# A change to a kernel

A Trainium2 kernel in Tile for eight cores. Each change is traced through the code before it is run; then its result is given, and at the end why.

## The inputs

From the reference program:

~~~python
D_MODEL = 1024
BATCH = 1
SEQ = 1024
DEPTH = 1
CHUNK = 64
N_META = 16
N_HEADS = 8
HEAD_DIM = 64
V_HEAD_DIM = 2 * HEAD_DIM
ATT_QK = N_HEADS * 2 * HEAD_DIM
ATT_V = N_HEADS * V_HEAD_DIM
CONV_CH = D_MODEL
CONV_K = 31
D_FF = 2816
FFN_CONV_K = 3
QB = 128
NEG_INF = -1e30
IN_COLS = 2 * ATT_QK + ATT_V + 2 * CONV_CH + 2 * D_MODEL
kernel_name = "hybrid_diffattn_conformer_conv_stream_block"
_drawn_inputs = setup_float32
def setup_float32(seed: int = 0) -> dict:
    key = jax.random.key(0)
    ks = jax.random.split(key, 24)
    f32 = jnp.float32
    nrm = lambda k, shape, scale: (jax.random.normal(k, shape, f32) * scale)
    gain = lambda k, shape: 1.0 + 0.05 * jax.random.normal(k, shape, f32)
    L = DEPTH
    return {
        "x": nrm(ks[0], (BATCH, SEQ, D_MODEL), 1.0),
        "meta_tokens": nrm(ks[1], (N_META, D_MODEL), 0.5),
        "norm_mix_w": gain(ks[2], (L, D_MODEL)),
        "w_in": nrm(ks[3], (L, D_MODEL, IN_COLS), D_MODEL ** -0.5),
        "lambda_q1": nrm(ks[4], (L, HEAD_DIM), 0.1),
        "lambda_k1": nrm(ks[5], (L, HEAD_DIM), 0.1),
        "lambda_q2": nrm(ks[6], (L, HEAD_DIM), 0.1),
        "lambda_k2": nrm(ks[7], (L, HEAD_DIM), 0.1),
        "subln_w": gain(ks[8], (L, V_HEAD_DIM)),
        "conv_dw_w": nrm(ks[9], (L, CONV_K, CONV_CH), CONV_K ** -0.5),
        "conv_dw_b": nrm(ks[10], (L, CONV_CH), 0.02),
        "conv_ln_w": gain(ks[11], (L, CONV_CH)),
        "conv_ln_b": nrm(ks[12], (L, CONV_CH), 0.02),
        "w_conv_out": nrm(ks[13], (L, CONV_CH, D_MODEL), CONV_CH ** -0.5),
        "w_out": nrm(ks[14], (L, D_MODEL, D_MODEL), D_MODEL ** -0.5),
        "norm_ffn_w": gain(ks[15], (L, D_MODEL)),
        "w_up": nrm(ks[16], (L, D_MODEL, 2 * D_FF), D_MODEL ** -0.5),
        "ffn_dw_w": nrm(ks[17], (L, FFN_CONV_K, 2 * D_FF), FFN_CONV_K ** -0.5),
        "ffn_dw_b": nrm(ks[18], (L, 2 * D_FF), 0.02),
        "w_down": nrm(ks[19], (L, D_FF, D_MODEL), D_FF ** -0.5),
        "norm_final_w": gain(ks[20], (D_MODEL,)),
    }
def setup_float32(seed=0):
    import zlib
    import numpy as np
    out = dict(_drawn_inputs(seed))
    spreads = {}
    factors = {'lambda_k1': 4.194,
     'lambda_q2': 4.465,
     'conv_dw_b': 4.839,
     'conv_ln_w': 2.966,
     'conv_ln_b': 8.0,
     'ffn_dw_b': 4.263,
     'subln_w': 3.628,
     'norm_ffn_w': 2.941}
    for name, (base, spread) in spreads.items():
        noise = np.random.default_rng([zlib.crc32(name.encode()), seed]).standard_normal(out[name].shape)
        drawn = base * np.exp(spread * noise) if base else spread * noise
        out[name] = __import__('jax').numpy.asarray(drawn.astype(out[name].dtype))
    for name, factor in factors.items():
        out[name] = (out[name] * factor).astype(out[name].dtype)
    return out
def setup_inputs():
    return {k: jnp.asarray(v).astype(jnp.bfloat16) for k, v in setup_float32(0).items()}
~~~

## The kernel

This version passes the check below.

~~~python
import concourse.bass as bass
import concourse.tile as tile
from concourse import mybir
from concourse.libnrt import PhysicalAddress, get_dma_mask_from_physical, logical_to_physical_core_id
from concourse.masks import make_identity
BF = mybir.dt.bfloat16
F32 = mybir.dt.float32
ACT = mybir.ActivationFunctionType
ALU = mybir.AluOpType
AX = mybir.AxisListType
GROUPS = [list(range(8))]
NP = 1040
CHUNKS = [(0, 400), (400, 784), (784, 1040)]
SEC = {"q": 0, "k": 1, "v": 2, "ga": 3, "gb": 4, "gatt": 5, "gconv": 6}
def input_shard_spec():
    ax = ("core_a", "core_b", "hbm")
    return {
        "conv_dw_w": (None, None, ax),
        "conv_dw_b": (None, ax),
    }
def kernel(tc, ins, outs):
    nc = tc.nc
    V, S, G, T, SY = nc.vector, nc.scalar, nc.gpsimd, nc.tensor, nc.sync
    x = ins["x"]
    out = outs[0]
    pid = SY.partition_id()
    from contextlib import ExitStack
    with ExitStack() as es:
        arena = es.enter_context(tc.tile_pool(name="arena", bufs=1))
        const = es.enter_context(tc.tile_pool(name="const", bufs=1))
        work = es.enter_context(tc.tile_pool(name="work", bufs=1))
        small = es.enter_context(tc.tile_pool(name="small", bufs=6))
        att_es = ExitStack()
        dram = es.enter_context(tc.tile_pool(name="dram", bufs=1, space=bass.MemoryType.DRAM))
        rot = att_es.enter_context(tc.tile_pool(name="rot", bufs=2))
        att = att_es.enter_context(tc.tile_pool(name="att", bufs=1))
        psum_es = ExitStack()
        pb = psum_es.enter_context(tc.tile_pool(name="pb", bufs=2, space=bass.MemoryType.PSUM))
        pa_ = psum_es.enter_context(tc.tile_pool(name="pa_", bufs=2, space=bass.MemoryType.PSUM))
        po_ = psum_es.enter_context(tc.tile_pool(name="po_", bufs=1, space=bass.MemoryType.PSUM))
        pf_ = psum_es.enter_context(tc.tile_pool(name="pf_", bufs=1, space=bass.MemoryType.PSUM))
        def psa(shape, dt, name):
            return pa_.tile(shape, dt, name=name, tag="a")
        def pso(shape, dt, name):
            return po_.tile(shape, dt, name=name, tag="o")
        def psf(shape, dt, name):
            return pf_.tile(shape, dt, name=name, tag="f")
        w_co = arena.tile([128, 8, 1024], BF, name="w_co", offset=0)
        w_o = arena.tile([128, 8, 1024], BF, name="w_o", offset=16384)
        nTh = [arena.tile([128, 8, 4, 128], BF, name=f"nT{h}", offset=90112 + 8192 * h) for h in range(2)]
        nTm = arena.tile([128, 8, 16], BF, name="nTm", offset=106496)
        wi = {}
        for n, s in SEC.items():
            wi[n] = arena.tile([128, 8, 128], BF, name=f"wi_{n}", offset=106752 + 2048 * s)
        XOFF = 32768
        U4OFF = 121088
        ident = const.tile([128, 128], BF, name="ident")
        make_identity(nc, ident[:])
        ones_inv = const.tile([128, 128], BF, name="ones_inv")
        V.memset(ones_inv[:], 1.0 / 1024)
        identf = const.tile([128, 128], F32, name="identf")
        V.tensor_copy(identf[:], ident[:])
        onesf = const.tile([128, 128], F32, name="onesf")
        V.memset(onesf[:], 1.0)
        onesb = const.tile([128, 128], BF, name="onesb")
        V.memset(onesb[:], 1.0)
        eps6 = const.tile([128, 1], F32, name="eps6")
        V.memset(eps6[:], 1e-6)
        warm = const.tile([128, 1], F32, name="warm")
        S.activation(warm[:], eps6[:], ACT.Sqrt)
        mhalf = const.tile([128, 1], F32, name="mhalf")
        V.memset(mhalf[:], -0.5)
        def rpow(o, i, eps):
            n = o.shape[0]
            G.tensor_single_scalar(o, i, eps, ALU.add)
            G.tensor_tensor(o, o, mhalf[:n], ALU.pow)
        xl = work.tile([128, 1024], BF, name="xl", tag="xl")
        xm = arena.tile([16, 1024], BF, name="xm", offset=49152)
        vecm = const.tile([8, 128], BF, name="vecm")
        vec1 = const.tile([128, 128], BF, name="vec1")
        vec2 = const.tile([128, 128], BF, name="vec2")
        def rows(name, n):
            a = ins[name]
            a = a[0] if len(a.shape) == 2 else a
            return a.rearrange("(r c) -> r c", c=128)
        def load_wi(n):
            src = ins["w_in"][0].rearrange("(k p) c -> p k c", p=128)
            return SY.dma_start(wi[n][:], src[:, :, bass.ds(pid * 128 + SEC[n] * 1024, 128)])
        SY.dma_start(xl[:], x[0, bass.ds(pid * 128, 128), :])
        S.dma_start(xm[:], ins["meta_tokens"][:, :])
        S.dma_start(vecm[:], rows("norm_mix_w", 8))
        for n in ("gb", "ga", "k"):
            load_wi(n)
        V.memset(vec1[:], 0.0)
        V.memset(vec2[:], 0.0)
        cw = const.tile([8, 4, 128], BF, name="cw")
        V.memset(cw[:], 0.0)
        man = tc.manual_schedule(engines={mybir.EngineType.PE, mybir.EngineType.Activation, mybir.EngineType.DVE, mybir.EngineType.Pool})
        man.__enter__()
        VC1 = const.tile([128, 128], F32, name="VC1")
        VC2 = const.tile([128, 88], F32, name="VC2")
        upad = arena.tile([128, 1072], BF, name="upad", offset=129664)
        S1 = work.tile([128, 8, 2, 130], BF, name="S1")
        S2 = work.tile([128, 8, 130], BF, name="S2")
        kT = att.tile([128, NP], BF, name="kT")
        qT = att.tile([128, NP], BF, name="qT")
        sa = att.tile([128, NP], BF, name="sa")
        vx = att.tile([128, 9, 128], BF, name="vx")
        V.memset(upad[:, 0:30], 0.0)
        V.memset(upad[:, 1070:1072], 0.0)
        V.memset(vx[:, 8, :], 0.0)
        xT = work.tile([128, 8, 130], BF, name="xT")
        ssc = const.tile([128, 4], F32, name="ssc")
        mine = [arena.tile([128, 4, 128], BF, name=f"mine{h}", offset=XOFF + 1024 * h) for h in range(2)]
        wmix = const.tile([128, 8], F32, name="wmix")
        wb = lambda a, b, n: wmix[:, a:b].unsqueeze(2).to_broadcast([128, b - a, n])
        sqj = rot.tile([128, 1024], BF, name="sqj", tag="at")
        S.activation(sqj[:16], xm[:], ACT.Square, scale=1.0 / 32, accum_out=ssc[:16, 3:4])
        S.activation(ssc[:16, 3:4], ssc[:16, 3:4], ACT.Sqrt, bias=eps6[:16])
        pvm = psf([128, 8], BF, "pvm")
        T.transpose(pvm[:], vecm[:], ident[0:8, 0:8])
        V.tensor_copy(wmix[:], pvm[:])
        sqj = rot.tile([128, 1024], BF, name="sqj", tag="at")
        S.activation(sqj[:, 0:576], xl[:, 0:576], ACT.Square, scale=1.0 / 32, accum_out=ssc[:, 0:1])
        V.scalar_tensor_tensor(sqj[:, 576:1024], xl[:, 576:1024], 1.0 / 1024, xl[:, 576:1024], ALU.mult, ALU.mult,
                               accum_out=ssc[:, 1:2])
        V.tensor_single_scalar(ssc[:, 1:2], ssc[:, 1:2], 1e-6, ALU.add)
        S.activation(ssc[:, 2:3], ssc[:, 0:1], ACT.Sqrt, bias=ssc[:, 1:2])
        S.activation(warm[:], eps6[:], ACT.Tanh)
        V.reciprocal(ssc[:, 2:3], ssc[:, 2:3])
        ptl = pb.tile([128, 8, 128], BF, name="ptl", tag="s")
        for k in range(8):
            T.transpose(ptl[:, k, :], xl[:, 128 * k:128 * (k + 1)], ident[:])
        S.copy(xT[:, :, 2:130], ptl[:])
        xn = rot.tile([128, 1024], BF, name="xn")
        pt = pb.tile([128, 8, 128], BF, name="pt", tag="s")
        for h in range(2):
            V.tensor_scalar(xn[:, 512 * h:512 * h + 512], xl[:, 512 * h:512 * h + 512], ssc[:, 2:3], None, ALU.mult)
        for h in range(2):
            for k in range(4 * h, 4 * h + 4):
                T.transpose(pt[:, k, :], xn[:, 128 * k:128 * (k + 1)], ident[:])
            gate_in = V.tensor_tensor(mine[h][:], pt[:, 4 * h:4 * h + 4, :], wb(4 * h, 4 * h + 4, 128), ALU.mult)
        V.reciprocal(ssc[:16, 3:4], ssc[:16, 3:4])
        xnm = rot.tile([128, 1024], BF, name="xn")
        V.tensor_scalar(xnm[:16], xm[:], ssc[:16, 3:4], None, ALU.mult)
        pw = psf([128, 512], F32, "pw")
        for a in range(4):
            T.matmul(pw[:], ident[:], xl[:, 0:512], start=True, stop=True)
        ptm = psa([128, 8, 16], BF, "ptm")
        for k in range(8):
            T.transpose(ptm[:, k, :], xnm[:16, 128 * k:128 * (k + 1)], ident[:16, :16])
        for a in range(4):
            T.matmul(pw[:], ident[:], xl[:, 0:512], start=True, stop=True)
        V.tensor_tensor(nTm[:], ptm[:], wb(0, 8, 16), ALU.mult)
        with tc.collective(replica_groups=GROUPS, shared_outs=[nTh[0][:], nTh[1][:]], sems=2) as cc:
            incs = [cc.remote_dma_broadcast_einops(nTh[h][:].rearrange("p r k f -> p r (k f)"),
                                                   mine[h][:].rearrange("p k f -> p (k f)"),
                                                   remote_sem=cc.sems[h], repeat="R p f -> S p R f") for h in range(2)]
            for h in range(2):
                cc.wait_inc(cc.sems[h], incs[h], acquire=[nTh[h][:]])
        def after_bcast(d):
            tc.add_manual_dep(d.ins, gate_in.ins.name,
                              mybir.DependencyInfo(mybir.DependencyClass.Sync, mybir.DependencyReason.DATA),
                              reason="after the gather has started")
        after_bcast(load_wi("q"))
        wsrc = ins["conv_dw_w"][0]
        SY.dma_start(cw[0:7], wsrc[0:28, :].rearrange("(s r) c -> s r c", r=4))
        SY.dma_start(cw[7:8, 0:3], wsrc[28:31, :].rearrange("(s r) c -> s r c", r=3))
        lam4 = const.tile([128, 4, 64], BF, name="lam4")
        for q, n in enumerate(["lambda_q1", "lambda_k1", "lambda_q2", "lambda_k2"]):
            SY.dma_start(lam4[:, q, :], ins[n][0:1, :].to_broadcast([128, 64]))
        SY.dma_start(vec1[8:16, :], rows("conv_ln_w", 8))
        SY.dma_start(vec1[16:24, :], rows("conv_ln_b", 8))
        SY.dma_start(vec1[24:32, :], rows("norm_ffn_w", 8))
        SY.dma_start(vec1[32:76, :], rows("ffn_dw_b", 44))
        SY.dma_start(vec1[76:77, :], ins["conv_dw_b"][:, :])
        subb = const.tile([128, 128], BF, name="subb")
        SY.dma_start(subb[:], ins["subln_w"][0:1, :].to_broadcast([128, 128]))
        SY.dma_start(vec1[80:124, :], ins["ffn_dw_w"][0, 0].rearrange("(r c) -> r c", c=128))
        SY.dma_start(vec2[0:44, :], ins["ffn_dw_w"][0, 1].rearrange("(r c) -> r c", c=128))
        last_vec = SY.dma_start(vec2[44:88, :], ins["ffn_dw_w"][0, 2].rearrange("(r c) -> r c", c=128))
        for n in ("v", "gconv", "gatt"):
            load_wi(n)
        hh = dram.tile([16, 1024], BF, name="hh")
        SY.dma_start(hh[0:2, :], ins["meta_tokens"][14:16, :])
        SY.dma_start(hh[2:16, :].rearrange("(s t) d -> s t d", t=2),
                    x[0].rearrange("(s t) d -> s t d", t=128)[0:7, 126:128, :])
        def pj(n, c, p, ks=range(8)):
            for k in ks:
                T.matmul(p.rearrange("p (n f) -> p n f", f=128), wi[n][:, k, :], nTh[k // 4][:, 4 * c:4 * c + 4, k % 4, :],
                         start=(k == 0), stop=(k == 7), skip_group_check=True)
        def pjm(n, p):
            for k in range(8):
                T.matmul(p, wi[n][:, k, :], nTm[:, k, :], start=(k == 0), stop=(k == 7), skip_group_check=True)
        th = rot.tile([128, 1024], BF, name="th", tag="xn")
        half = lambda c: slice(512 * c, 512 * c + 512)
        pg = {n: pb.tile([128, 1024], F32, name=f"pj_{n}", tag="s") for n in ("gb", "ga")}
        for n in ("gb", "ga"):
            for c in range(2):
                pj(n, c, pg[n][:, half(c)], range(4))
        pm = pso([128, 512], F32, "pm")
        pjm("gb", pm[:, 0:16])
        pjm("ga", pm[:, 16:32])
        pjm("k", pm[:, 32:48])
        thm = small.tile([128, 16], BF, name="thm")
        S.activation(thm[:], pm[:, 0:16], ACT.Tanh, scale=0.5)
        V.scalar_tensor_tensor(upad[:, 30:46], thm[:], 1.0, pm[:, 16:32], ALU.add, ALU.mult)
        V.tensor_copy(kT[:, 0:16], pm[:, 32:48])
        for n in ("gb", "ga"):
            for c in range(2):
                pj(n, c, pg[n][:, half(c)], range(4, 8))
            for c in range(2):
                if n == "gb":
                    S.activation(th[:, half(c)], pg[n][:, half(c)], ACT.Tanh, scale=0.5)
                else:
                    V.scalar_tensor_tensor(upad[:, 46 + 512 * c:558 + 512 * c], th[:, half(c)], 1.0, pg[n][:, half(c)],
                                           ALU.add, ALU.mult)
        U4 = arena.tile([128, 4, 1068], BF, name="U4", offset=U4OFF)
        for g in range(4):
            for r in range(4):
                last_u4 = SY.dma_start(U4[32 * r:32 * r + 32, g, :], upad[32 * g:32 * g + 32, r:r + 1068])
        xh = work.tile([2, 1024], BF, name="xh")
        SY.dma_start(xh[:], hh[bass.ds(pid * 2, 2), :])
        maskq = const.tile([128, 128], BF, name="maskq")
        maskk = const.tile([128, 64], BF, name="maskk")
        G.memset(maskq[:], 0.0)
        for m in range(2):
            G.memset(maskq[64 * m:64 * m + 1, 0:64], -1e30)
        G.memset(maskk[:], 1.0)
        for c in range(2):
            pk = psa([128, 512], F32, "pj_k")
            pj("k", c, pk[:])
            V.tensor_copy(kT[:, 16 + 512 * c:528 + 512 * c], pk[:])
        pv1 = psa([128, 128], BF, "pv1")
        T.transpose(pv1[:], vec1[:], ident[:])
        V.tensor_copy(VC1[:], pv1[:])
        pv2 = psf([128, 128], BF, "pv2")
        T.transpose(pv2[:], vec2[:], ident[:])
        V.tensor_copy(VC2[:], pv2[:, 0:88])
        lnh = const.tile([128, 16], F32, name="lnh")
        V.tensor_single_scalar(lnh[:], VC1[:, 8:24], 0.5, ALU.mult)
        subw = const.tile([128, 128], F32, name="subw")
        V.tensor_single_scalar(subw[:], subb[:], 0.8, ALU.mult)
        wffn = VC1[:, 24:32]
        bff = VC1[:, 32:76]
        cb = VC1[:, 76:77]
        fw = [VC1[:, 80:124], VC2[:, 0:44], VC2[:, 44:88]]
        lp = const.tile([128, 2, 64], F32, name="lp")
        V.tensor_tensor(lp[:], lam4[:, 0::2, :], lam4[:, 1::2, :], ALU.mult)
        ls = const.tile([128, 2], F32, name="ls")
        V.tensor_reduce(ls[:], lp[:], AX.X, ALU.add)
        le = const.tile([128, 2], F32, name="le")
        S.activation(le[:], ls[:], ACT.Exp)
        nlam = const.tile([128, 1], F32, name="nlam")
        V.tensor_scalar(nlam[:], le[:, 1:2], le[:, 0:1], -0.2, ALU.subtract, ALU.add)
        cw4 = const.tile([128, 4, 8], F32, name="cw4")
        pq = pb.tile([128, 1024], F32, name="pj_q", tag="s")
        pjm("q", pm[:, 48:64])
        S.activation(qT[:, 0:16], pm[:, 48:64], ACT.Copy, scale=0.125)
        for c in range(2):
            pj("q", c, pq[:, half(c)])
        S.activation(qT[:, 528:1040], pq[:, half(1)], ACT.Copy, scale=0.125)
        S.activation(qT[:, 16:528], pq[:, half(0)], ACT.Copy, scale=0.125)
        pc = psa([128, 4, 8], BF, "pc")
        cwg = const.tile([8, 4, 4, 32], BF, name="cwg")
        V.tensor_copy(cwg[:], cw[:].rearrange("s r (g c) -> s g r c", g=4))
        for g in range(4):
            T.transpose(pc[:, g, :], cwg[:, g].rearrange("s r c -> s (r c)"), ident[0:8, 0:8])
        V.tensor_single_scalar(cw4[:], pc[:], 0.5, ALU.mult)
        m32 = const.tile([128, 32], BF, name="m32")
        V.tensor_copy(m32[0:32], ident[0:32, 0:32])
        for r in range(1, 4):
            V.tensor_copy(m32[32 * r:32 * r + 32], ident[32 * r:32 * r + 32, 32 * r:32 * r + 32])
        WC = const.tile([128, 32, 32], BF, name="WC")
        G.tensor_tensor(WC[:], m32[:].unsqueeze(1).to_broadcast([128, 32, 32]),
                        cw4[:].rearrange("p g s -> p (g s)").unsqueeze(2).to_broadcast([128, 32, 32]), ALU.mult)
        def halo_x():
            pt2 = psa([128, 8, 2], BF, "ptl2")
            for k in range(8):
                T.transpose(pt2[:, k, :], xh[:, 128 * k:128 * (k + 1)], ident[0:2, 0:2])
            S.copy(xT[:, :, 0:2], pt2[:])
        def windows(dst, c):
            t0, t1 = CHUNKS[c]
            lo = max(t0, 16)
            s0 = (lo - 16) // 128
            n = (t1 - lo) // 128
            return dst[:, s0:s0 + n, 2:130], lo - t0
        def v3(p, off, n):
            return p[:, off:off + 128 * n].rearrange("p (n f) -> p n f", f=128)
        def do_v(g, mk):
            p = mk([128, 4, 128], F32, f"pv_{g}")
            if g == 2:
                for k in range(8):
                    T.matmul(p[:16, 0, :], nTm[:, k, :], wi["v"][:, k, :], start=(k == 0), stop=(k == 7))
                V.tensor_copy(vx[:16, 8, :], p[:16, 0, :])
                return
            for a in range(4):
                for k in range(8):
                    T.matmul(p[:, a, :], nTh[k // 4][:, 4 * g + a, k % 4, :], wi["v"][:, k, :],
                             start=(k == 0), stop=(k == 7))
            (S.copy if g == 1 else V.tensor_copy)(vx[:, 4 * g:4 * g + 4, :], p[:])
        gatt_p = {}
        def gatt_a(c):
            p = gatt_p[c] = psf([128, 512], F32, f"pj_gatt{c}")[:]
            pj("gatt", c, p, range(4))
            return lambda: None
        def gatt_b(c):
            p = gatt_p[c]
            pj("gatt", c, p, range(4, 8))
            if c == 1:
                pm = OB[:, 432:448]
                pjm("gatt", pm)
            S.activation(sa[:, 16 + 512 * c:528 + 512 * c], p, ACT.Tanh, scale=0.5)
            if c == 1:
                S.activation(sa[:, 0:16], pm, ACT.Tanh, scale=0.5)
            return lambda: None
        def do_gconv(c, mk=psf):
            if c == 2:
                p = OB[:, 416:432]
                pjm("gconv", p)
                S.activation(S1[:, 0, 1, 0:2], p[:, 14:16], ACT.Tanh, scale=0.5)
                return
            p = mk([128, 512], F32, f"pj_gconv{c}")
            pj("gconv", c, p[:])
            return lambda: S.activation(S1[:, 4 * c:4 * c + 4, 1, 2:130], v3(p, 0, 4), ACT.Tanh, scale=0.5)
        def do_conv(c, mk=psf):
            t0, t1 = CHUNKS[c]
            n = t1 - t0
            p = mk([128, 512], F32, f"cv{c}")
            for s in range(8):
                for g in range(4):
                    T.matmul(p[32 * g:32 * g + 32, 0:n], WC[:, g * 8 + s, :], U4[:, g, t0 + 4 * s:t0 + 4 * s + n],
                             start=(s == 0), stop=(s == 7), tile_position=(0, 32 * g))
            def ev():
                dst, off = windows(S1[:, :, 0, :], c)
                S.activation(dst, v3(p, off, dst.shape[1]), ACT.Identity, bias=cb)
                if c == 0:
                    S.activation(S1[:, 0, 0, 0:2], p[:, 14:16], ACT.Identity, bias=cb)
            return ev
        R1 = work.tile([128, 8, 2, 130], BF, name="R1", tag="R1")
        def ex1():
            G.tensor_copy(S1[:, 1:8, 0, 0:2], S1[:, 0:7, 0, 128:130])
            G.tensor_copy(S1[:, 1:8, 1, 0:2], S1[:, 0:7, 1, 128:130])
            with tc.collective(replica_groups=GROUPS, shared_outs=[R1[:]], sems=1) as cc:
                inc = cc.remote_dma_broadcast_einops(
                    R1[:].rearrange("p r a f -> p r (a f)"), S1[:].rearrange("p r a f -> p r (a f)"),
                    remote_sem=cc.sems[0], rearrange="R p S f -> S p R f")
                cc.wait_inc(cc.sems[0], inc, acquire=[R1[:]])
        P = [att.tile([128, 1152], BF, name=f"P{a}") for a in range(4)]
        OB = pso([128, 512], F32, "OB")
        OBb = OB[:].bitcast(BF)
        def gate(i):
            n = 3 if i == 0 else 1
            d = S2[:, i:i + n, 2:130]
            V.scalar_tensor_tensor(d, sa[:, 16 + 128 * i:16 + 128 * (i + n)].rearrange("p (n f) -> p n f", f=128), 1.0, d,
                                   ALU.add, ALU.mult)
        class Tl:
            def __init__(self, n, i):
                self.i, self.buf = i, n % 2
                self.nq, self.q0, self.nk = (16, 0, 0) if i < 0 else (128, 16 + 128 * i, 128 * (i + 1))
                self.n = self.nk + 16
                self.split = self.n > 1024
                self.nt = i + 2
                self.nmx = small.tile([128, 2], F32, name="nmx")
                self.l2 = small.tile([128, 2], F32, name="l2")
                self.cc = small.tile([128, 1], F32, name="cc")
                self.e0 = small.tile([128, 1], F32, name="e0")
                self.oss = small.tile([128, 1], F32, name="oss")
                self.ors = small.tile([128, 1], F32, name="ors")
                self.po = OB[:, 128 * self.buf:128 * self.buf + 128]
                self.pot = OBb[:, 512 + 128 * self.buf:640 + 128 * self.buf]
                self.sp, self.sp2 = {}, {}
            def mt(self, m):
                if m == 0:
                    return OB[:, 400:416]
                if 1 not in self.sp2:
                    self.sp2[1] = psf([128, 16], F32, "mt1")
                return self.sp2[1][:]
            def S(self, m):
                nq, q0, nk = self.nq, self.q0, self.nk
                mm = slice(64 * m, 64 * m + 64)
                sp = self.sp[m] = pb.tile([128, 1024], F32, name=f"s{m}", tag="s")
                for k0 in range(0, nk, 512):
                    kn = min(512, nk - k0)
                    T.matmul(sp[:nq, k0:k0 + kn], qT[mm, q0:q0 + nq], kT[mm, 16 + k0:16 + k0 + kn],
                             start=True, stop=k0 + kn < nk, skip_group_check=True)
                if nk:
                    T.matmul(sp[:nq, nk - 64:nk], maskq[mm, :], maskk[mm, :], start=False, stop=True,
                             skip_group_check=True)
                dst = self.mt(m)[:nq] if self.split else sp[:nq, nk:nk + 16]
                T.matmul(dst, qT[mm, q0:q0 + nq], kT[mm, 0:16], start=True, stop=True, skip_group_check=True)
            def pz(self, m):
                G.memset(P[2 * m + self.buf][:self.nq, self.n:self.nk + 128], 0.0)
            def mx(self, m):
                nq = self.nq
                nn = self.nk if self.split else self.n
                V.tensor_reduce(self.nmx[:nq, m:m + 1], self.sp[m][:nq, 0:nn], AX.X, ALU.max, negate=True)
                if self.split:
                    nm2 = small.tile([128, 1], F32, name="nm2")
                    V.tensor_reduce(nm2[:], self.mt(m), AX.X, ALU.max, negate=True)
                    V.tensor_tensor(self.nmx[:, m:m + 1], self.nmx[:, m:m + 1], nm2[:], ALU.min)
            def ex(self, m):
                nq = self.nq
                Pm = P[2 * m + self.buf]
                nn = self.nk if self.split else self.n
                S.activation(Pm[:nq, 0:nn], self.sp[m][:nq, 0:nn], ACT.Exp, bias=self.nmx[:nq, m:m + 1],
                             accum_out=self.l2[:nq, m:m + 1])
                if self.split:
                    l3 = small.tile([128, 1], F32, name="l3")
                    S.activation(Pm[:nq, nn:nn + 16], self.mt(m), ACT.Exp, bias=self.nmx[:nq, m:m + 1],
                                 accum_out=l3[:nq])
                    V.tensor_tensor(self.l2[:nq, m:m + 1], self.l2[:nq, m:m + 1], l3[:nq], ALU.add)
            def c0(self):
                nq = self.nq
                V.tensor_tensor(self.cc[:nq], self.l2[:nq, 0:1], nlam[:nq], ALU.mult)
                G.tensor_scalar(self.e0[:nq], self.l2[:nq, 0:1], self.l2[:nq, 0:1], 1e-6, ALU.mult, ALU.mult)
            def d1(self):
                nq = self.nq
                rl = small.tile([128, 1], F32, name="rl")
                V.reciprocal(rl[:nq], self.l2[:nq, 1:2])
                self.D1 = rot.tile([128, 128], BF, name="D1")
                self.ATs = rot.tile([128, 9, 128], BF, name="ATs", tag="at")
                V.tensor_scalar(self.D1[:nq, :nq], ident[:nq, :nq], self.cc[:nq], rl[:nq], ALU.mult, ALU.mult)
            def AT(self, g0, pat=None):
                nq = self.nq
                gn = min(4, self.nt - g0)
                if gn <= 0:
                    return lambda eng: None
                pat = psa([128, 4, 128], F32, "pat") if pat is None else pat
                for a in range(gn):
                    ks = slice(128 * (g0 + a), 128 * (g0 + a) + 128)
                    T.matmul(pat[:, a, :nq], P[self.buf][:nq, ks], ident[:nq, :nq], start=True, stop=False)
                    T.matmul(pat[:, a, :nq], P[2 + self.buf][:nq, ks], self.D1[:nq, :nq], start=False, stop=True)
                return lambda eng: eng(self.ATs[:, g0:g0 + gn, :nq], pat[:, 0:gn, :nq])
            def own_bank(self, b):
                self.po = b[:, 0:128]
                self.pot = b[:, 128:192].bitcast(BF)
            def AV(self):
                nq, nt = self.nq, self.nt
                for kt in range(nt):
                    T.matmul(self.po[:nq, :], self.ATs[:, kt, :nq], vx[:, kt if kt < nt - 1 else 8, :],
                             start=(kt == 0), stop=(kt == nt - 1), skip_group_check=True)
            def sq(self):
                nq = self.nq
                osq = rot.tile([128, 128], F32, name="osq")
                S.activation(osq[:nq], self.po[:nq], ACT.Square, scale=128 ** -0.5, accum_out=self.oss[:nq])
                G.tensor_tensor(self.ors[:nq], self.oss[:nq], self.e0[:nq], ALU.add)
                G.tensor_tensor(self.ors[:nq], self.ors[:nq], mhalf[:nq], ALU.pow)
            def fin_a(self):
                nq = self.nq
                on = rot.tile([128, 128], BF, name="on")
                V.scalar_tensor_tensor(on[:nq], self.po[:nq], self.ors[:nq], subw[:nq], ALU.mult, ALU.mult)
                self.on = on
            def fin_p(self):
                nq = self.nq
                T.transpose(self.pot[:, :nq], self.on[:nq, :], ident[:nq, :nq])
            def fin_b(self):
                i = self.i
                if i < 0:
                    V.scalar_tensor_tensor(S2[:, 0, 0:2], sa[:, 14:16], 1.0, self.pot[:, 14:16], ALU.add, ALU.mult)
                elif i in (7, 0, 1, 2):
                    V.tensor_copy(S2[:, i, 2:130], self.pot)
                else:
                    V.scalar_tensor_tensor(S2[:, i, 2:130], sa[:, self.q0:self.q0 + 128], 1.0, self.pot, ALU.add, ALU.mult)
        w_in_flight = [last_u4, last_u4]
        def load_w(dst, src):
            d = SY.dma_start(dst, src)
            tc.add_manual_dep(d.ins, w_in_flight[-2].ins.name,
                              mybir.DependencyInfo(mybir.DependencyClass.Sync, mybir.DependencyReason.DATA),
                              reason="pace")
            w_in_flight.append(d)
        for w, n in ((w_co, "w_conv_out"), (w_o, "w_out")):
            src = ins[n][0].rearrange("(k p) c -> p k c", p=128)
            for k in range(0, 8, 2):
                load_w(w[:, k:k + 2, :], src[:, k:k + 2, :])
        wu_src = ins["w_up"][0].rearrange("(k p) c -> p k c", p=128)
        wu = {}
        for b in range(11):
            for h in range(2):
                idx = 2 * b + h
                off = 32768 + 4096 * idx if idx < 14 else 90112 + 4096 * (idx - 14)
                wu[b, h] = arena.tile([128, 8, 256], BF, name=f"wu{idx}", offset=off)
        wd = {}
        def load_u(idx):
            b, h = idx // 2, idx % 2
            load_w(wu[b, h][:], wu_src[:, :, 2816 * h + 256 * b:2816 * h + 256 * (b + 1)])
        wd_src = ins["w_down"][0].rearrange("(i p) c -> p i c", p=128)
        def load_d(b):
            wd[b] = arena.tile([128, 2, 1024], BF, name=f"wd{b}", offset=122880 + 4096 * b if b < 3 else 4096 * (b - 3))
            load_w(wd[b][:], wd_src[:, 2 * b:2 * b + 2, :])
        def hold_loads(after):
            w_in_flight.append(after)
            w_in_flight.append(after)
        wf = const.tile([128, 1024], BF, name="wf")
        load_w(wf[:], ins["norm_final_w"][:].unsqueeze(0).to_broadcast([128, 1024]))
        load_u(0)
        load_u(1)
        b8 = lambda a: a.unsqueeze(1).to_broadcast([128, 8, 130])
        def tstat(p, c, src):
            for o, lo in ((0, 2), (1, 0)):
                for k in range(8):
                    T.matmul(p[:, c + o:c + o + 1], src[:, k, lo:lo + 128], ones_inv[:, 0:1], start=(k == 0), stop=(k == 7))
        def spread(p, cols, dt=F32):
            n = len(cols)
            idn, one = (identf, onesf) if dt == F32 else (ident, onesb)
            R = work.tile([128, 2, 128], dt, name=f"R{dt}")
            Rh = work.tile([2, 2, 2], dt, name=f"Rh{dt}")
            for a, col in enumerate(cols):
                V.tensor_scalar(R[:, a, :], idn[:], col[:, 0:1], None, ALU.mult)
                V.tensor_scalar(Rh[:, a, :], idn[0:2, 0:2], col[0:2, 1:2], None, ALU.mult)
            T.matmul(p[:, 0:128 * n], one[:], R[:, 0:n, :].rearrange("p a f -> p (a f)"), start=True, stop=True)
            T.matmul(p[:, 256:256 + 2 * n], one[0:2, :], Rh[:, 0:n, :].rearrange("p a f -> p (a f)"), start=True, stop=True)
        usq = work.tile([128, 8, 130], BF, name="usq", tag="usq")
        z2 = work.tile([128, 2, 8, 130], BF, name="z", tag="z")
        z = z2[:, 0]
        thz = work.tile([128, 8, 130], BF, name="thz", tag="thz")
        st = work.tile([128, 4], F32, name="st")
        var = work.tile([128, 2], F32, name="var")
        prs = work.tile([128, 2, 130], BF, name="prs")
        def ln1():
            hold["r1"] = G.tensor_tensor(usq[:, 0:4], R1[:, 0:4, 0, :], R1[:, 0:4, 0, :], ALU.mult)
            S.activation(usq[:, 4:8], R1[:, 4:8, 0, :], ACT.Square)
        hold = {}
        def ln2():
            hold["pst"] = pst = OB[:, 448:452]
            tstat(pst, 0, R1[:, :, 0, :])
            tstat(pst, 2, usq)
        def ln2b(c):
            if c == 0:
                V.tensor_copy(st[:], hold["pst"])
            elif c == 1:
                V.tensor_tensor(var[:], st[:, 0:2], st[:, 0:2], ALU.mult)
            elif c == 2:
                V.tensor_tensor(var[:], st[:, 2:4], var[:], ALU.subtract)
            else:
                V.tensor_scalar(var[:], var[:], 0.0, 1e-5, ALU.max, ALU.add)
                G.tensor_tensor(var[:], var[:], mhalf[:].to_broadcast([128, 2]), ALU.pow)
        def ln3():
            pr = psa([128, 260], F32, "pr")
            spread(pr, [var, st], BF)
            hold["pr"] = pr
        def ln3b():
            pr = hold["pr"]
            S.copy(prs[:, :, 2:130], pr[:, 0:256].rearrange("p (a f) -> p a f", a=2))
            S.copy(prs[:, :, 0:2], pr[:, 256:260].rearrange("p (a f) -> p a f", a=2))
        def ln4(c):
            for eng, a, b in ((V, 0, 6), (G, 6, 8)):
                bc = lambda c: prs[:, c, :].unsqueeze(1).to_broadcast([128, b - a, 130])
                if c == 0:
                    eng.tensor_tensor(z[:, a:b], R1[:, a:b, 0, :], bc(1), ALU.subtract)
                else:
                    eng.tensor_tensor(z[:, a:b], z[:, a:b], bc(0), ALU.mult)
        def ln5(ks):
            for k in ks:
                if k < 4:
                    V.tensor_scalar(z[:, k, :], z[:, k, :], lnh[:, k:k + 1], lnh[:, 8 + k:9 + k], ALU.mult, ALU.add)
                else:
                    S.activation(z[:, k, :], z[:, k, :], ACT.Identity, scale=lnh[:, k:k + 1], bias=lnh[:, 8 + k:9 + k])
        def ln5b():
            S.activation(thz[:], z, ACT.Tanh)
        def ln6():
            V.scalar_tensor_tensor(usq[:], thz[:], 1.0, z, ALU.add, ALU.mult)
        m2 = work.tile([128, 8, 130], BF, name="m2", tag="m2")
        GRP = ((0, 3), (3, 3), (6, 2))
        def dgroup(w, rhs, n):
            j0, jn = GRP[n]
            p = (psa if n % 2 else psf)([128, 3, 130], F32, "dm")
            for a in range(jn):
                for k in range(8):
                    T.matmul(p[:, a, :], w[:, k, 128 * (j0 + a):128 * (j0 + a + 1)], rhs[:, k, :],
                             start=(k == 0), stop=(k == 7))
            return j0, jn, p[:, 0:jn, :]
        def post_co(g):
            j, n, p = g
            V.scalar_tensor_tensor(m2[:, j:j + n, :], R1[:, j:j + n, 1, :], 1.0, p, ALU.add, ALU.mult)
        vcp, scp = V.tensor_copy, S.copy
        order = [7, 0, 1, 2, 6, 5, 4, 3, -1]
        tl = {0: Tl(0, order[0]), 1: Tl(1, order[1])}
        for m in range(2):
            tl[0].pz(m)
            tl[1].pz(m)
        tl[0].S(0)
        tl[0].mx(0)
        tl[0].S(1)
        tl[0].ex(0)
        tl[0].mx(1)
        do_v(0, psa)
        tl[0].ex(1)
        tl[1].S(0)
        tl[1].mx(0)
        tl[1].ex(0)
        do_v(1, psa)
        do_v(2, psa)
        tl[1].S(1)
        def two(a, b):
            def ev():
                a()
                b()
            return ev
        fill = [
            (lambda: do_gconv(0, psf), lambda: (do_gconv(2), do_gconv(1, psa))[1], {}),
            (lambda: do_conv(0, psf), lambda: do_conv(1, psa), {}),
            (lambda: do_conv(2, psf), None, {"end": [ex1]}),
            (lambda: gatt_a(1), None, {"evac": [halo_x], "end": [ln1]}),
            (lambda: gatt_b(1), None, {"evac": [ln2, lambda: ln2b(0), lambda: ln2b(1), lambda: ln2b(2), lambda: ln2b(3)],
                                       "end": [lambda: gate(7), ln3, ln3b]}),
            (lambda: gatt_a(0), None, {"mx1": [lambda: ln4(0)], "evac": [lambda: ln4(1)], "end": [lambda: ln5((4, 5, 0, 1))]}),
            (lambda: gatt_b(0), None, {"mx1": [lambda: ln5((2, 3))], "ex1": [lambda: ln5((6, 7))], "evac": [ln5b], "end": [ln6]}),
        ]
        co = {}
        def co_block(j):
            g = (0, 0, 0, 1, 1, 1, 2, 2)[j]
            if j in (0, 3, 6):
                co[g] = (psf if g == 2 else psa)([128, 3, 130], F32, f"dm{g}")
            for k in range(8):
                T.matmul(co[g][:, j - 3 * g, :], w_co[:, k, 128 * j:128 * j + 128], usq[:, k, :],
                         start=(k == 0), stop=(k == 7))
        tl[2] = Tl(2, order[2])
        tl[2].S(0)
        for n in range(7):
            fa, fb, side = fill[n]
            def do(place):
                for f in side.get(place, ()):
                    f()
            old, prev, cur, nxt, nn = tl.get(n - 2), tl.get(n - 1), tl[n], tl[n + 1], tl[n + 2]
            cur.c0()
            do("c0")
            cur.d1()
            nxt.mx(1)
            do("mx1")
            nxt.ex(1)
            do("ex1")
            if old:
                old.fin_a()
            do("fin_a")
            nn.mx(0)
            e0 = cur.AT(0)
            e1 = cur.AT(4)
            if old:
                old.fin_p()
            nn.S(1)
            if old:
                old.fin_b()
            e0(scp)
            e1(vcp)
            cur.AT(8)(vcp)
            nn.pz(0)
            nn.pz(1)
            nn.ex(0)
            do("evac")
            f1 = fa() if fa else None
            if prev:
                prev.AV()
                prev.sq()
            if n < 2:
                f1()
                fb()()
            if n + 3 < 9:
                tl[n + 3] = Tl(n + 3, order[n + 3])
                tl[n + 3].S(0)
            if n >= 2:
                f1()
            do("end")
            if n == 3:
                hold_loads(hold["r1"])
                for idx in range(2, 14):
                    load_u(idx)
        c5, c6, c7, c8 = tl[5], tl[6], tl[7], tl[8]
        c7.c0()
        c7.d1()
        c8.mx(1)
        c8.ex(1)
        c6.own_bank(psf([128, 512], F32, "pol"))
        c6.AV()
        c6.sq()
        e0 = c7.AT(0)
        e1 = c7.AT(4)
        c8.c0()
        c8.d1()
        c7.own_bank(pb.tile([128, 1024], F32, name="pol7", tag="s")[:, 0:512])
        b8 = pb.tile([128, 1024], F32, name="pol8", tag="s")
        c8.own_bank(b8[:, 512:1024])
        e8 = c8.AT(0, b8[:, 0:512].rearrange("p (a f) -> p a f", a=4))
        e0(scp)
        e1(vcp)
        e8(scp)
        c5.fin_a()
        c5.fin_p()
        c7.AV()
        c8.AV()
        c7.sq()
        c8.sq()
        c5.fin_b()
        gate(0)
        c6.fin_a()
        c6.fin_p()
        c6.fin_b()
        co_block(0)
        c7.fin_a()
        c8.fin_a()
        c7.fin_p()
        c8.fin_p()
        c7.fin_b()
        c8.fin_b()
        V.tensor_copy(S2[:, 1:8, 0:2], S2[:, 0:7, 128:130])
        R2 = work.tile([128, 8, 130], BF, name="R2")
        with tc.collective(replica_groups=GROUPS, shared_outs=[R2[:]], sems=1) as cc:
            inc = cc.remote_dma_broadcast_einops(R2[:], S2[:], remote_sem=cc.sems[0], rearrange="R p S f -> S p R f")
            cc.wait_inc(cc.sems[0], inc, acquire=[R2[:]])
        mT = work.tile([128, 8, 130], BF, name="mT")
        for j in range(1, 8):
            co_block(j)
            if j in (2, 5, 7):
                g = j // 3
                post_co((GRP[g][0], GRP[g][1], co[g][:, 0:GRP[g][1], :]))
        for j, n in GRP:
            got_r2 = V.tensor_tensor(mT[:, j:j + n], m2[:, j:j + n], R2[:, j:j + n], ALU.add)
        h2 = work.tile([128, 8, 130], F32, name="h2", tag="z")
        hsq = work.tile([128, 8, 130], BF, name="hsq", tag="usq")
        hw = work.tile([128, 8, 130], BF, name="hw", tag="R1")
        def post_o(j, n, p):
            V.scalar_tensor_tensor(h2[:, j:j + n, :], p, 0.5, xT[:, j:j + n, :], ALU.mult, ALU.add)
            S.activation(hsq[:, j:j + n, :], h2[:, j:j + n, :], ACT.Square)
            V.tensor_tensor(hw[:, j:j + n, :], h2[:, j:j + n, :], wffn[:, j:j + n].unsqueeze(2).to_broadcast([128, n, 130]),
                            ALU.mult)
        for n in range(3):
            post_o(*dgroup(w_o, mT, n))
        S.activation(warm[:], eps6[:], ACT.Silu)
        hb = work.tile([128, 8, 128], BF, name="hb", tag="m2")
        S.copy(hb[:], h2[:, :, 2:130])
        r2 = work.tile([128, 2], F32, name="r2")
        r2b = work.tile([128, 130], F32, name="r2b")
        n2 = work.tile([128, 8, 130], BF, name="n2", tag="thz")
        psum_es.close()
        att_es.close()
        rot = es.enter_context(tc.tile_pool(name="ffn", bufs=2, reuse_waits="tile"))
        hold_loads(got_r2)
        for b, us in ((0, ()), (1, ()), (2, ()), (3, ()), (4, (14, 15)), (5, (16, 17)), (6, (18, 19)), (7, (20, 21)), (8, ()), (9, ()), (10, ())):
            load_d(b)
            for idx in us:
                load_u(idx)
        with tc.tile_pool(name="pa", bufs=1, space=bass.MemoryType.PSUM) as pa, \
                tc.tile_pool(name="pu", bufs=6, space=bass.MemoryType.PSUM) as pu:
            acc = [pa.tile([128, 512], F32, name=f"acc{h}") for h in range(2)]
            RAW = 4
            ups, aTs = {}, {}
            def up(i, h):
                b, o = i // 2, 128 * (i % 2)
                if h == 0:
                    ups[i] = pu.tile([128, 2, 130], F32, name="up")
                src = hw if i < RAW else n2
                for k in range(8):
                    T.matmul(ups[i][:, h, :], wu[b, h][:, k, o:o + 128], src[:, k, :], start=(k == 0), stop=(k == 7))
            gs = {}
            def st_n(i):
                pn = rot.tile([128, 2, 130], F32, name="pn")
                V.tensor_tensor(pn[:], ups[i][:], r2b[:].unsqueeze(1).to_broadcast([128, 2, 130]), ALU.mult)
                ups[i] = pn
            def st_a(i):
                gs[i] = []
                for h in range(2):
                    ci = 22 * h + i
                    g0 = rot.tile([128, 128], F32, name=f"g0{h}")
                    S.activation(g0[:], ups[i][:, h, 2:130], ACT.Identity, bias=bff[:, ci:ci + 1], scale=fw[2][:, ci:ci + 1])
                    gs[i].append(g0)
            def st_b(i):
                for t, h in ((1, 0), (1, 1), (0, 0), (0, 1)) if i < 21 else ((1, 0), (0, 0), (1, 1), (0, 1)):
                    ci = 22 * h + i
                    g1 = rot.tile([128, 128], F32, name=f"g{t}{h}b")
                    V.scalar_tensor_tensor(g1[:], ups[i][:, h, t:t + 128], fw[t][:, ci:ci + 1], gs[i][h][:],
                                           ALU.mult, ALU.add)
                    gs[i][h] = g1
            def st_c(i):
                sg = rot.tile([128, 128], F32, name="sg")
                S.activation(sg[:], gs[i][0][:], ACT.Silu)
                aTs[i] = rot.tile([128, 128], BF, name="aT", bufs=3)
                (G if i < 21 else V).tensor_tensor(aTs[i][:], sg[:], gs[i][1][:], ALU.mult)
            def down(i):
                for h in range(2):
                    T.matmul(acc[h][:], aTs[i][:], wd[i // 2][:, i % 2, 512 * h:512 * h + 512],
                             start=(i == 0), stop=False, skip_group_check=True)
                if i == 0:
                    for j in range(8):
                        T.matmul(acc[j // 4][:, 128 * (j % 4):128 * (j % 4) + 128], hb[:, j, :], ident[:], start=False, stop=False,
                                 skip_group_check=True)
            up(0, 0)
            stt = pu.tile([128, 2, 130], F32, name="up")
            tstat(stt[:, 0, :], 0, hsq)
            V.tensor_single_scalar(r2[:], stt[:, 0, 0:2], 1e-6, ALU.add)
            G.tensor_tensor(r2[:], r2[:], mhalf[:].to_broadcast([128, 2]), ALU.pow)
            up(0, 1)
            up(1, 0)
            up(1, 1)
            spr = pu.tile([128, 2, 130], F32, name="up")[:].rearrange("p a f -> p (a f)")
            spread(spr, [r2])
            V.tensor_copy(r2b[:, 2:130], spr[:, 0:128])
            V.tensor_copy(r2b[:, 0:2], spr[:, 256:258])
            for i in (2, 3):
                up(i, 0)
                up(i, 1)
            st_n(0)
            for k in (0, 4):
                V.tensor_tensor(n2[:, k:k + 4, :], hw[:, k:k + 4, :],
                                r2b[:].unsqueeze(1).to_broadcast([128, 4, 130]), ALU.mult)
            for i in range(23):
                if i < 22:
                    st_a(i)
                if i + 1 < RAW:
                    st_n(i + 1)
                if i:
                    st_c(i - 1)
                if i < 22:
                    st_b(i)
                if i + 4 < 22:
                    up(i + 4, 0)
                    up(i + 4, 1)
                if i:
                    down(i - 1)
            man.__exit__(None, None, None)
            fss = small.tile([128, 3], F32, name="fss")
            accw = [rot.tile([128, 512], F32, name=f"accw{h}", bufs=1) for h in range(2)]
            fin = [rot.tile([128, 512], BF, name=f"fin{h}", bufs=1) for h in range(2)]
            for h in range(2):
                fs = rot.tile([128, 512], BF, name="fs")
                S.activation(fs[:], acc[h][:], ACT.Square, scale=1.0 / 32, accum_out=fss[:, h:h + 1])
                V.tensor_tensor(accw[1 - h][:], acc[1 - h][:], wf[:, 512 * (1 - h):512 * (1 - h) + 512], ALU.mult)
            frs = fss[:, 2:3]
            G.tensor_scalar(frs, fss[:, 0:1], fss[:, 1:2], 1e-6, ALU.add, ALU.add)
            G.tensor_tensor(frs, frs, mhalf[:], ALU.pow)
            S.activation(fin[0][:], accw[0][:], ACT.Copy, scale=frs)
            V.tensor_scalar(fin[1][:], accw[1][:], frs, None, ALU.mult)
        grp = [(1, 3), (4, 5), (2, 7), (6,)]
        fall = [[arena.tile([128, len(g), 512], BF, name=f"fall{a}{h}", offset=90112 + 2048 * (4 * h + a)) for h in range(2)]
                for a, g in enumerate(grp)]
        slot = {r: (a, g.index(r)) for a, g in enumerate(grp) for r in g}
        with tc.collective(replica_groups=GROUPS, shared_outs=[f[:] for p in fall for f in p], sems=14) as cc:
            for arm in tc.SwitchCoreId([mybir.EngineType.Pool]):
                r = arm.logical % 8
                phys = [logical_to_physical_core_id(arm.logical - r + a, arm.node_id_4) for a in range(8)]
                mask = [get_dma_mask_from_physical(p, phys[0]) for p in phys]
                if r:
                    to = PhysicalAddress.from_phys(phys[0], node_id=arm.node_id_4)
                    a, o = slot[r]
                    for h in range(2):
                        cc.remote_dma(fall[a][h][:, o, :], fin[h][:], remote_sem=cc.sems[2 * r - 2 + h], pid=to.pnc,
                                      routing_id=to.rid, dma_engine_mask=mask[r])
                else:
                    cc.wait_entry_barrier(synchronizes=[])
                    for h in range(2):
                        for a, g in enumerate(grp):
                            for r in g:
                                cc.wait_inc(cc.sems[2 * r - 2 + h], mask[r].bit_count(), acquire=[fall[a][h][:]])
        orows = out[0].rearrange("(r p) d -> p r d", p=128)
        with tc.If(pid == 0):
            for h in range(2):
                SY.dma_start(orows[:, 0, 512 * h:512 * h + 512], fin[h][:])
            for h in range(2):
                for a, g in enumerate(grp):
                    step = g[1] - g[0] if len(g) > 1 else 1
                    SY.dma_start(orows[:, g[0]:g[-1] + 1:step, 512 * h:512 * h + 512], fall[a][h][:])
~~~

## The check

Each version is built for the chip and then run in the instruction-level simulator with its race detector on. The run must end, and the outputs must be finite and agree with the reference within bounds. A version can fail by a data race, a semaphore race, a deadlock, NaN or inf, wrong values, a read of memory that it has not written, or a refusal by the build. The simulator fills memory that was never written with NaN and refuses most reads of bytes that still belong to an earlier tile. Tile gives a tile its slot at its first write; tiles of one tag take their slots in the order in which the code first writes them, while other ready work may be reordered; a deadlock over slots is found when the kernel is built. The race detector takes semaphore waits and drains, with what follows from them, as order. Queue order serves between TensorE's matmuls and transposes, except in the row-tile case below; on another engine it does not order a compute instruction's write after an earlier compute instruction's read, whatever the distance. It also counts as data races, when nothing orders them, two engines on one PSUM bank and 32-partition quadrant, reads included; two matmuls from different row tiles of one tiling mode into one bank and quadrant; and two Pool instructions in which different Q7 cores both read or both write the same 16 partitions, the cores being counted from each operand's start partition. A wait on an engine's compute instruction covers its earlier compute instructions. Most reads of SBUF or PSUM bytes last written under another tensor's name are refused, padding included.

## Change 1, to the kernel above

~~~diff
--- before.py
+++ after.py
@@ -421,12 +421,14 @@
                 self.D1 = rot.tile([128, 128], BF, name="D1")
                 self.ATs = rot.tile([128, 9, 128], BF, name="ATs", tag="at")
                 V.tensor_scalar(self.D1[:nq, :nq], ident[:nq, :nq], self.cc[:nq], rl[:nq], ALU.mult, ALU.mult)
-            def AT(self, g0, pat=None):
+            def AT(self, g0, pat=None, heat=0):
                 nq = self.nq
                 gn = min(4, self.nt - g0)
                 if gn <= 0:
                     return lambda eng: None
                 pat = psa([128, 4, 128], F32, "pat") if pat is None else pat
+                for a in range(heat):
+                    T.matmul(pat[:], ident[:], xT[:, 0:4, 0:128], start=True, stop=True, skip_group_check=True)
                 for a in range(gn):
                     ks = slice(128 * (g0 + a), 128 * (g0 + a) + 128)
                     T.matmul(pat[:, a, :nq], P[self.buf][:nq, ks], ident[:nq, :nq], start=True, stop=False)
@@ -602,10 +604,9 @@
             (lambda: do_conv(0, psf), lambda: do_conv(1, psa), {}),
             (lambda: do_conv(2, psf), None, {"end": [ex1]}),
             (lambda: gatt_a(1), None, {"evac": [halo_x], "end": [ln1]}),
-            (lambda: gatt_b(1), None, {"evac": [ln2, lambda: ln2b(0), lambda: ln2b(1), lambda: ln2b(2), lambda: ln2b(3)],
-                                       "end": [lambda: gate(7), ln3, ln3b]}),
-            (lambda: gatt_a(0), None, {"mx1": [lambda: ln4(0)], "evac": [lambda: ln4(1)], "end": [lambda: ln5((4, 5, 0, 1))]}),
-            (lambda: gatt_b(0), None, {"mx1": [lambda: ln5((2, 3))], "ex1": [lambda: ln5((6, 7))], "evac": [ln5b], "end": [ln6]}),
+            (lambda: gatt_b(1), None, {"evac": [ln2, lambda: ln2b(0), lambda: ln2b(1), lambda: ln2b(2), lambda: ln2b(3)]}),
+            (lambda: gatt_a(0), None, {"mx1": [ln3], "evac": [ln3b, lambda: gate(7)], "end": [lambda: ln4(0)]}),
+            (lambda: gatt_b(0), None, {"mx1": [lambda: ln4(1)], "evac": [lambda: ln5(range(8))]}),
         ]
         co = {}
         def co_block(j):
@@ -634,7 +635,7 @@
                 old.fin_a()
             do("fin_a")
             nn.mx(0)
-            e0 = cur.AT(0)
+            e0 = cur.AT(0, heat=3 if n >= 3 else 0)
             e1 = cur.AT(4)
             if old:
                 old.fin_p()
@@ -668,12 +669,13 @@
         c5, c6, c7, c8 = tl[5], tl[6], tl[7], tl[8]
         c7.c0()
         c7.d1()
+        c6.own_bank(psf([128, 512], F32, "pol"))
+        c6.AV()
         c8.mx(1)
         c8.ex(1)
-        c6.own_bank(psf([128, 512], F32, "pol"))
-        c6.AV()
         c6.sq()
-        e0 = c7.AT(0)
+        ln5b()
+        e0 = c7.AT(0, heat=3)
         e1 = c7.AT(4)
         c8.c0()
         c8.d1()
@@ -681,20 +683,21 @@
         b8 = pb.tile([128, 1024], F32, name="pol8", tag="s")
         c8.own_bank(b8[:, 512:1024])
         e8 = c8.AT(0, b8[:, 0:512].rearrange("p (a f) -> p a f", a=4))
-        e0(scp)
+        e0(vcp)
         e1(vcp)
         e8(scp)
         c5.fin_a()
-        c5.fin_p()
         c7.AV()
         c8.AV()
+        c5.fin_p()
         c7.sq()
         c8.sq()
+        ln6()
         c5.fin_b()
-        gate(0)
         c6.fin_a()
         c6.fin_p()
         c6.fin_b()
+        gate(0)
         co_block(0)
         c7.fin_a()
         c8.fin_a()
~~~

### Trace

1. Hunks in the diff's order.
- `AT` gains `heat`: up to three matmuls write all of `pat` (tag "a", one PSUM bank) from `ident` and `xT[:, 0:4, 0:128]`.
- `fill[4]` loses `gate(7), ln3, ln3b`. `fill[5]` gets `mx1: ln3`, `evac: ln3b, gate(7)`, `end: ln4(0)`. `fill[6]` gets `mx1: ln4(1)`, `evac: ln5(range(8))`, and loses `ln5b`, `ln6`.
- The loop calls `cur.AT(0, heat=3 if n >= 3 else 0)`.
- Tail: `c6.own_bank`/`c6.AV` go before `c8.mx(1)`; `ln5b()` follows `c6.sq()`; `c7.AT(0, heat=3)`.
- Tail: `e0` goes to VectorE; `c5.fin_p` follows `c8.AV`; `ln6()` precedes `c5.fin_b`; `gate(0)` moves after `c6.fin_b`.

2. Heat operands. `pat` is [128,4,128] F32, 512 columns, one bank. `ident` and `xT` are BF in SBUF, and the moving operand is 4 x 128 = 512 columns. The Trainium skill's PSUM page allows 512 fp32 output columns per matmul, so the shape is legal. The following `start=True` matmuls overwrite the columns that they use. Each `first_mm` clears bits of the bank only, and the a-th pair finishes before the next begins, so no open group is damaged.

3. Who writes `xT[:, 0:4, 0:128]` before the heat? `S.copy(xT[:, :, 2:130], ptl[:])` writes columns 2 to 129 early on. Columns 0 and 1 come only from `halo_x`: `S.copy(xT[:, :, 0:2], pt2[:])`. Counting `fill` from zero: 0 gconv, 1 conv, 2 `do_conv(2)` with `ex1`, 3 `gatt_a(1)` with `"evac": [halo_x]`. In trip n=3 the order is `e0 = cur.AT(0, heat=3 ...)`, then much later `do("evac")`. The first three heat matmuls therefore read eight columns (two in each of four k) of `xT` that nobody has written. `xT` has its own tag in a `bufs=1` pool, and no earlier write under its name covers them. That would be a read of unwritten memory in the simulator, if the run gets that far. At n=4 and later the columns are written.

4. Slots of tag "a" come next, with `bufs=2`, because `ln3` now allocates `pr = psa([128, 260], F32, "pr")` in the middle of trip n=5. `order = [7, 0, 1, 2, 6, 5, 4, 3, -1]`, so at n=5 cur is i=5: `nt = 7`, `nk = 768`, `n = 784`. `nn` is `tl[7]`, i=3: `nk = 512`, `n = 528`, not split. Both have `buf = 1`.

Order of tag "a" first writes in trip 5:
- `do("mx1")` runs `ln3`: `pr`, one slot.
- `cur.AT(0, heat=3)`: gn = 4, second slot.
- `cur.AT(4)`: gn = min(4, 3) = 3, a third tile.

`AT(8)` has gn below zero and returns at once. The third tile needs a slot back. Tiles are first written in code order, so it takes `pr`'s, which is released when `pr`'s last reader is through.

5. Where is `pr` read? Only in `ln3b`: `S.copy(prs[:, :, 2:130], pr[:, 0:256]...)` and the second copy. Both are on ScalarE in `do("evac")`. The code before it on ScalarE in this trip is `nxt.ex(1)`, `e0(scp)`, `nn.ex(0)`. `tc.manual_schedule(engines={PE, Activation, DVE, Pool})` is entered before and closed only after the FFN, so these four queues follow the written order. So `ln3b` stands behind `nn.ex(0)`.

6. Can `nn.ex(0)` start without `cur.AT(4)`? It writes `Pm[:nq, 0:nn]` with `Pm = P[2 * 0 + 1]` = `P[1]`, columns 0 to 527. `cur.AT(4)` reads `P[self.buf][:nq, ks]` with `ks` = 512 to 639 for a=0, which is the same `P[1]`. Columns 512 to 527 overlap. The write must wait for the read, a write-after-read that Tile makes a wait. `nn.pz(0)` on Pool also writes `P[1]` columns 528 to 639, likewise after `AT(4)`.

So: `AT(4)` on TensorE waits for `pr`'s slot; the slot waits for `ln3b`; `ln3b` waits in the ScalarE queue behind `nn.ex(0)`; `nn.ex(0)` waits for `AT(4)` to read `P[1]`. The circle closes.

7. Could `e0` free the other slot for the third tile instead? `e0(scp)` is before `nn.ex(0)` and reads only the first pat, needing only `AT(0)` finished, so that slot does become free early. With two equal slots allocated from a free pool, the third tile might take whichever is free rather than `pr`'s. This corrects step 4, where a fixed slot was assumed: the language notes say "allocate slots from free pool". Then ScalarE: `nxt.ex(1)` needs `nxt.mx(1)` on VectorE, which is before `ln3`'s spread; `e0` needs TensorE through `AT(0)`. `e0` writes `ATs`, tag "at" of `rot` with two bufs; the previous holder two trips back is `tl[3]`, whose `AV` ran as `prev` in trip 4. So `e0` can run while `AT(4)` waits. With a free pool the slot of the first pat returns, and `AT(4)` goes on. Whether slots rotate or come from the pool decides; the notes say pool, so no cycle follows for certain.

8. Following that branch: `AT(4)` proceeds, `nn.ex(0)` follows, `ln3b` copies `pr`. `fa` uses tag "f", not "a". `ln3b` precedes `gate(7)` and `ln4(0)`, which reads `prs`. Trip 6: `ln4(1)`, then `ln5(range(8))`. In place of order, `z` passes through VectorE, Pool and ScalarE by tile dependencies. `gate(7)` reads `sa` columns 912 to 1039, written by `gatt_b(1)` in trip 4, and `S2[:, 7]`, written by `fin_b` of `tl[0]` in trip 2.

9. Tail. `c6.AV` needs `c6.ATs`, evacuated in trip 6. `psf` "pol" follows `gatt_b(0)`'s Tanh. `ln5b` reads `z` after `ln5`; `ln6` writes `usq` before `co_block(0)`. `c5.fin_p` writes `OBb`, while `c7.AV`/`c8.AV` write own banks. `gate(0)` still follows the `fin_b` of orders 0 to 2 and precedes `V.tensor_copy(S2[:, 1:8, 0:2], ...)`. No fault shows here.

10. Weighing. The slot cycle of step 6 depends on a fixed rotation and otherwise dissolves through `e0`. The read of step 3 is certain: in trip 3, TensorE's queue holds the heat before `halo_x`'s transposes, and the write of columns 0:2 comes after them. The results are overwritten in PSUM, so they would not reach an output, but the read itself meets unwritten bytes. Forecast: the simulator stops at the first heat matmul on unwritten `xT`; a build deadlock in trip 5 is second in likelihood.

Verdict before the run: it reads memory that it has not written, or goes out of bounds (chance of passing: 4 in 100).

### Result

The version read memory that it had not written, or went out of bounds.

~~~text
concourse.bass_interp.WorkerFailure: Worker process crashed during simulation: 1 (exit code 1), 2 (exit code 1), 3 (exit code 1), 4 (exit code 1), 5 (exit code 1), 6 (exit code 1), 7 (exit code 1), 8 (exit code 1)
Worker 1 raised RuntimeError: Attempt to read data for sbuf tensor xT_188 (id: 41) accessed memory that's partially uninitialized
(The other workers' errors are in this exception's `raised`, and on stderr.)
~~~

## Trying a fix

Step 3 found it: the refused tensor `xT_188` (id 41) is the `xT` of that step's heat matmul, and the uninitialized part is columns 0 and 1. Worker 1 reports this; exit code 1 covers all eight. Columns 2:130 keep the width and the heat.

~~~diff
--- before.py
+++ after.py
@@ -429,5 +429,5 @@
                 pat = psa([128, 4, 128], F32, "pat") if pat is None else pat
                 for a in range(heat):
-                    T.matmul(pat[:], ident[:], xT[:, 0:4, 0:128], start=True, stop=True, skip_group_check=True)
+                    T.matmul(pat[:], ident[:], xT[:, 0:4, 2:130], start=True, stop=True, skip_group_check=True)
                 for a in range(gn):
                     ks = slice(128 * (g0 + a), 128 * (g0 + a) + 128)
~~~

`S.copy(xT[:, :, 2:130], ptl[:])` writes all that the heat now reads, in the loop and in the tail. The shape stays 4 x 128, and `halo_x` writes other columns. The failing version was built and reached simulation, so the slot cycle in trip 5 did not close. A fault in the moved layer-norm steps or in the tail could still be hidden, but the tiles they share keep their writers first in the code. Chance of passing: 88 in 100.

The patched version passed the check.

The run confirms that unwritten bytes of `xT` were the fault and that the trace's slot cycle does not stop the build; the patched version was not run on a chip. The patch cures the fault for the check: the heat reads only written columns, with the same count and width, and gives up nothing of the change. By the code, calling `halo_x` before trip 3's `AT(0)` should also remove the unwritten read (not run). The moved hunks passed together; none was tested alone.

## Why change 1 failed

The rule that decides the case is the check's: the simulator refuses a plain matmul's read of bytes that nobody has written, whether or not the product is used. Before the change `xT` was first read by `post_o`, after the loop, when both copies into it had run.

A chip's results should be unharmed (not run): the heat only fills `pat`. Each column that is evacuated is first overwritten by an `AT` matmul with `start=True`, and the Trainium skill's PSUM page says that such a matmul overwrites rather than adds.

On a chip. Only the checker objects to this; by the code and the pages no harm to the result on a chip follows (not run).

The trace in hindsight. The forecast before the run was right, and step 3 decided it.

Step 4's "so it takes `pr`'s" and, in step 6, the wait of `AT(4)` for `pr`'s slot and "The circle closes" are false: the patched version keeps `ln3` at `mx1` and `ln3b` at `evac` in trip 5, with the same two `AT` tiles, and it builds, so no such cycle exists. Step 7 already withdrew them, resting on the free pool. Step 10 still ranked a build deadlock second; the result then showed that the failing version passed the build. The moves inside trips 5 and 6 (step 8) and in the tail (step 9) pass in the patched version.

To carry over. When filler matmuls are added to a loop, list for every column of their operand the instruction that writes it, and compare its place in the written order with the first trip that runs the filler, even if the product is thrown away.
